# A change to a kernel

A Trainium2 kernel in raw Bass. Each change is traced through the code before it is run; then its result is given, and at the end why.

## The inputs

From the reference program:

~~~python
D_MODEL = 2048
BATCH = 1
SEQ = 256
DEPTH = 2
N_MIXERS = 4
EPS = 1e-6
SSM_D_INNER = 2 * D_MODEL
SSM_HEAD_DIM = 64
SSM_N_HEADS = SSM_D_INNER // SSM_HEAD_DIM
SSM_N_GROUPS = 8
SSM_HEADS_PER_GROUP = SSM_N_HEADS // SSM_N_GROUPS
SSM_D_STATE = 128
SSM_CONV = 4
SSM_CHUNK = 128
SSM_CONV_DIM = SSM_D_INNER + 2 * SSM_N_GROUPS * SSM_D_STATE
SSM_IN_DIM = SSM_D_INNER + SSM_CONV_DIM + SSM_N_HEADS
NSA_N_HEADS = 16
NSA_HEAD_DIM = D_MODEL // NSA_N_HEADS
NSA_KV_GROUPS = 4
NSA_HEADS_PER_GROUP = NSA_N_HEADS // NSA_KV_GROUPS
NSA_KV_DIM = NSA_KV_GROUPS * NSA_HEAD_DIM
NSA_CMP_STRIDE = 16
NSA_CMP_BLOCK = 2 * NSA_CMP_STRIDE
NSA_CMP_HIDDEN = 256
NSA_SEL_BLOCK = 64
NSA_TOP_N = 16
NSA_WINDOW = 512
NSA_Q_BLOCK = 32
NSA_IN_DIM = NSA_N_HEADS * NSA_HEAD_DIM + 6 * NSA_KV_DIM + 3 * NSA_N_HEADS
NSA_FORCE = 1e4
GDN_QK_HEADS = 16
GDN_V_HEADS = 32
GDN_HEAD_DIM = 128
GDN_KEY_DIM = GDN_QK_HEADS * GDN_HEAD_DIM
GDN_VAL_DIM = GDN_V_HEADS * GDN_HEAD_DIM
GDN_CONV = 4
~~~

The reference program's inputs, by name, type and shape:

~~~text
x: float32 [1, 256, 2048]
mix_norm: float32 [2, 2048]
ffn_norm: float32 [2, 2048]
ssm_w_in: float32 [1, 2048, 10304]
ssm_conv_w: float32 [1, 4, 6144]
ssm_conv_b: float32 [1, 6144]
ssm_dt_bias: float32 [1, 64]
ssm_a_log: float32 [1, 64]
ssm_d: float32 [1, 64]
ssm_norm: float32 [1, 4096]
ssm_w_out: float32 [1, 4096, 2048]
nsa_w_in: float32 [1, 2048, 5168]
nsa_q_norm: float32 [1, 128]
nsa_k_norm: float32 [1, 128]
nsa_cmp_pos: float32 [1, 32, 128]
nsa_cmp_k_w1: float32 [1, 4096, 256]
nsa_cmp_k_w2: float32 [1, 256, 128]
nsa_cmp_v_w1: float32 [1, 4096, 256]
nsa_cmp_v_w2: float32 [1, 256, 128]
nsa_w_out: float32 [1, 2048, 2048]
gdn_w_in: float32 [0, 2048, 12352]
gdn_conv_w: float32 [0, 4, 8192]
gdn_a_log: float32 [0, 32]
gdn_dt_bias: float32 [0, 32]
gdn_norm: float32 [0, 128]
gdn_w_out: float32 [0, 4096, 2048]
sgu_w_in: float32 [0, 2048, 8192]
sgu_norm: float32 [0, 4096]
sgu_w_s: float32 [0, 16, 128, 128]
sgu_b_s: float32 [0, 16, 128]
sgu_w_out: float32 [0, 4096, 2048]
ffn_w_gu: float32 [2, 2048, 11264]
ffn_conv_w: float32 [2, 3, 5632]
ffn_conv_b: float32 [2, 5632]
ffn_w_down: float32 [2, 5632, 2048]
~~~

## The kernel

This version passes the check below. Parts that the changes do not touch are left out, as marked.

~~~python
from contextlib import ExitStack
import numpy as np
import concourse.bass as bass
from concourse import mybir
P = 128
T = 256
L = 128
D_TILES = 2048 // P
RING = 4
UNIT = 8
EPS = 1e-6
GROUPS = 8
GH = 8
HD = 64
XT_G = 4
HEADS = GROUPS * GH
S_TILES = XT_G * GROUPS
FFN_TILES = 5632 // P
KVG = 4
HPG = 4
NCMP = T // 16 - 1
CMP_L = 32
NEG = -1e30
FLOOR = -1e20
F32 = mybir.dt.float32
F32R = mybir.dt.float32r
ACT = mybir.ActivationFunctionType
ALU = mybir.AluOpType
AX = mybir.AxisListType
UNITS_OF = {16: [8, 8], 32: [8, 8, 8, 8], 44: [8, 7, 7, 8, 7, 7]}
CONST = {}
# ... lines 32 to 38 left out
N_CONST = _at
class Phase:
    def __init__(self, before, blocks, tiles, dram, first_tile=0, per_body=2):
        self.unit0 = before.unit0 + before.units if before else 0
        self.tile0 = before.tile0 + before.tiles if before else 0
        self.blocks, self.tiles, self.dram, self.first = blocks, tiles, dram, first_tile
        self.cuts = UNITS_OF[blocks]
        self.units = tiles * len(self.cuts)
        self.per_body = per_body
        self.body = per_body * len(self.cuts)
        self.n = tiles // per_body
        assert self.n == 1 or (self.body % RING == 0 and per_body % 2 == 0)
        self.sizes = [self.cuts[v % len(self.cuts)] for v in range(self.body)]
def trunk(nc, x_in, consts_in, head_in, w_ssm_in, w_ssm_out, w_gu0, w_gu1, w_down0, w_down1, w_nsa_in,
          w_cmp, w_cmp2, w_nsa_out, out):
    ph = {}
    last = None
    for name, blocks, tiles, dram, first, per in (
            ("dt", 16, 1, w_ssm_in, 0, 1), ("ssm", 16, 80, w_ssm_in, 1, 10), ("ssm_out", 32, 16, w_ssm_out, 0, 2),
            ("gu0", 16, 88, w_gu0, 0, 2), ("down0", 44, 16, w_down0, 0, 2),
            ("gates", 16, 1, w_nsa_in, 0, 1), ("kv", 16, 24, w_nsa_in, 1, 2), ("cmp", 32, 4, w_cmp, 0, 4),
            ("q", 16, 16, w_nsa_in, 25, 2), ("nsa_out", 16, 16, w_nsa_out, 0, 2),
            ("gu1", 16, 88, w_gu1, 0, 2), ("down1", 44, 16, w_down1, 0, 2)):
        last = ph[name] = Phase(last, blocks, tiles, dram, first, per)
    order = list(ph)
    unit_sizes = [n for name in order for n in ph[name].cuts * ph[name].tiles]
    ctx = ExitStack()
    with ctx:
        def sb(name, shape, dt=F32, on=None):
            return (on or ctx).enter_context(nc.sbuf_tensor(name, shape, dt))
        def sem(name):
            return ctx.enter_context(nc.semaphore(name))
        raw = sb("raw", [P, RING, UNIT * P])
        w_hi = sb("w_hi", [P, RING, UNIT * P], F32R)
        w_lo = sb("w_lo", [P, RING, UNIT * P], F32R)
        resid = sb("resid", [P, D_TILES, T])
        xn = sb("xn", [P, D_TILES, 2 * T], F32R)
        cst = sb("cst", [P, N_CONST])
        ones = sb("ones", [P, P])
        ident = sb("ident", [P, P])
        eps = sb("eps", [P, 1])
        cross = sb("cross", [P, 2, T])
        ssq = sb("ssq", [P, T])
        rstd = sb("rstd", [P, T])
        psq = sb("psq", [P, T])
        def col(name, i=0):
            a = CONST[name] + i
            return cst[:, a:a + 1]
        with ExitStack() as st:
            y_ssm = sb("y_ssm", [P, S_TILES, 2 * T], F32R, st)
            xf = sb("xf", [P, XT_G, T], F32, st)
            bc = sb("bc", [P, 2, T], F32, st)
            sz = sb("sz", [P, XT_G, T], F32, st)
            xdt = sb("xdt", [P, 2, XT_G * P], F32, st)
            xw = sb("xw", [P, XT_G * P], F32, st)
            sbt = sb("sbt", [P, 3 * L], F32, st)
            wcum = sb("wcum", [P, GH, 2, L], F32, st)
            cex = sb("cex", [P, GH, L], F32, st)
            yz = sb("yz", [P, XT_G, T], F32, st)
            grs = sb("grs", [P, T], F32, st)
            xpad = sb("xpad", [P, 3 + T], F32, st)
            cv = sb("cv", [P, T], F32, st)
            tk = sb("tk", [P, 5, HEADS], F32, st)
            hc = sb("hc", [HEADS, 2], F32, st)
            norm_a = [yz, sz]
        with ExitStack() as st:
            hid = sb("hid", [P, FFN_TILES, 2 * T], F32R, st)
            gpad = sb("gpad", [P, 2 + T], F32, st)
            gcv = sb("gcv", [P, T], F32, st)
            gact = sb("gact", [P, T], F32, st)
            up = sb("up", [P, T], F32, st)
            norm_f = [sb(f"norm_f{i}", [P, 4, T], F32, st) for i in range(2)]
        with ExitStack() as st:
            with ExitStack() as st2:
                cin = [sb(f"cin{i}", [P, CMP_L, 2 * KVG * NCMP], F32R, st2) for i in range(2)]
            o_nsa = sb("o_nsa", [P, D_TILES, 2 * T], F32R, st)
            kv = sb("kv", [P, 24, T], F32, st)
            q = sb("q", [P, D_TILES, T], F32, st)
            chid = sb("chid", [P, 4, KVG * NCMP], F32, st)
            w2 = sb("w2", [P, 4, P], F32, st)
            kvt = sb("kvt", [P, KVG, 4, P], F32, st)
            gate = sb("gate", [P, T], F32, st)
            gate_t = sb("gate_t", [P, 2, 48], F32, st)
            kcn = sb("kcn", [P, KVG * NCMP], F32, st)
            vcn = sb("vcn", [NCMP, KVG, P], F32, st)
            vcs = sb("vcs", [NCMP, P], F32, st)
            rq = sb("rq", [P, 2, D_TILES], F32, st)
            kqn = sb("kqn", [P, 1], F32, st)
            pr = sb("pr", [P, 2, 2, 3 * L], F32, st)
            prc = sb("prc", [P, 2, 2, NCMP + 1], F32, st)
            pt = sb("pt", [P, 2, 4 * L], F32, st)
            msk = sb("msk", [P, 3 * L], F32, st)
            mskc = sb("mskc", [P, 2, NCMP], F32, st)
            mx = sb("mx", [P, 2, 6], F32, st)
            nm = sb("nm", [P, 2, 6], F32, st)
            den = sb("den", [P, 2, 6], F32, st)
            cf = sb("cf", [P, 2, 6], F32, st)
            norm_n = [q[:, 0:4], q[:, 4:8]]
            cin_f = [q[:, 8 * i:8 * i + 8].rearrange("p a t -> p (a t)")[:, 0:CMP_L * KVG * NCMP].rearrange(
                "p (l g n) -> p l g n", l=CMP_L, g=KVG) for i in range(2)]
            ksq = [q[:, 2 * n:2 * n + 2].rearrange("p a t -> p (a t)") for n in range(4)]
            kcsq = q[:, 8, 0:KVG * NCMP]
            krs = [kv[:, 2 * n:2 * n + 2].rearrange("p a t -> p (a t)") for n in range(4)]
            keys = [kv[:, a:a + 2].rearrange("p a t -> p (a t)") for a in (8, 10, 16, 18)]
            krc = sb("krc", [P, KVG * NCMP], F32, st)
            qsq = [kv[:, 4 * i:4 * i + 4] for i in range(2)]
            q_st = kv[:, 0:4]
            v_st = kv[:, 6:8].rearrange("p a t -> p (a t)")
        ps = [ctx.enter_context(nc.psum_tensor(f"ps{i}", [P, 2 * T], F32)) for i in range(8)]
        cum_dram = nc.dram_tensor("cum_scratch", (HEADS, T), F32, kind="Internal").ap()
        raw_landed = [sem(f"raw_landed{i}") for i in range(RING)]
        unit_rounded = sem("unit_rounded")
        unit_split = sem("unit_split")
        unit_used = sem("unit_used")
        cross_copied = sem("cross_copied")
        tile_out = sem("tile_out")
        x_landed = [sem(f"x_landed{c}") for c in range(4)]
        consts_landed = sem("consts_landed")
        ones_set, ident_set, eps_set = sem("ones_set"), sem("ident_set"), sem("eps_set")
        ident_zero = sem("ident_zero")
        resid_step = sem("resid_step")
        sq_formed, ssq_step = sem("sq_formed"), sem("ssq_step")
        ssum_done, std_ready, rstd_ready = sem("ssum_done"), sem("std_ready"), sem("rstd_ready")
        norm_y, xn_rounded, xn_ready = sem("norm_y"), sem("xn_rounded"), sem("xn_ready")
        out_stored = sem("out_stored")
        dt_abs, dt_exp, dt_step = sem("dt_abs"), sem("dt_exp"), sem("dt_step")
        a_exp, cum_ready, ncum_ready = sem("a_exp"), sem("cum_ready"), sem("ncum_ready")
        wend_ready, cum_stored, tk_formed, tk_ready = sem("wend_ready"), sem("cum_stored"), sem("tk_formed"), sem("tk_ready")
        pad_set, conv_begun, conv_tap, conv_act = sem("pad_set"), sem("conv_begun"), sem("conv_tap"), sem("conv_act")
        z_act = sem("z_act")
        turned, xdt_ready, xw_ready, sbt_ready = sem("turned"), sem("xdt_ready"), sem("xw_ready"), sem("sbt_ready")
        cum_landed, ecum_ready, cum_masked, cex_ready = sem("cum_landed"), sem("ecum_ready"), sem("cum_masked"), sem("cex_ready")
        decay_ready, w_ready, state_done, state_ready = sem("decay_ready"), sem("w_ready"), sem("state_done"), sem("state_ready")
        xd_ready, y_done, yz_step, ysq_ready = sem("xd_ready"), sem("y_done"), sem("yz_step"), sem("ysq_ready")
        gss_done, gstd_ready, grs_ready = sem("gss_done"), sem("gstd_ready"), sem("grs_ready")
        yn_ready, y_rounded, y_ready = sem("yn_ready"), sem("y_rounded"), sem("y_ready")
        gpad_set, gconv_begun, gtap, gate_act = sem("gpad_set"), sem("gconv_begun"), sem("gtap"), sem("gate_act")
        h_formed, hid_rounded, hid_ready = sem("h_formed"), sem("hid_rounded"), sem("hid_ready")
        w2_landed, cin_formed, cin_rounded, cin_ready = sem("w2_landed"), sem("cin_formed"), sem("cin_rounded"), sem("cin_ready")
        chid_ready = sem("chid_ready")
        kcmp_done, vcmp_done, kcmp_out, vcmp_out = sem("kcmp_done"), sem("vcmp_done"), sem("kcmp_out"), sem("vcmp_out")
        ksq_ready, kss_done, kstd_ready, krs_ready, k_ready = sem("ksq_ready"), sem("kss_done"), sem("kstd_ready"), sem("krs_ready"), sem("k_ready")
        kqn_ready, vt_done, vt_ready = sem("kqn_ready"), sem("vt_done"), sem("vt_ready")
        gexp_ready, gsig_step, gt_done, gt_ready = sem("gexp_ready"), sem("gsig_step"), sem("gt_done"), sem("gt_ready")
        qsq_ready, qss_done, qstd_ready, rq_step = sem("qsq_ready"), sem("qss_done"), sem("qstd_ready"), sem("rq_step")
        floor_set, mask_zero, mask_ready = sem("floor_set"), sem("mask_zero"), sem("mask_ready")
        cmp_masked, cmp_max = sem("cmp_masked"), sem("cmp_max")
        staged, scores_done, masked, nm_ready, exp_done = sem("staged"), sem("scores_done"), sem("masked"), sem("nm_ready"), sem("exp_done")
        den_step, cf_ready, probs_ready, turned_p, pt0_ready = sem("den_step"), sem("cf_ready"), sem("probs_ready"), sem("turned_p"), sem("pt0_ready")
        o_done, pt1_ready, o_rounded, o_ready = sem("o_done"), sem("pt1_ready"), sem("o_rounded"), sem("o_ready")
        def loop(eng, first, n, body):
            if n - first == 1:
                body(first)
            elif n > first:
                with eng.Fori(first, n) as i:
                    body(i)
        def bodies(eng, p, body):
            loop(eng, 0, p.n - 1, lambda i: body(i, (p.sizes * 3)[RING:]))
            end = p.unit0 + p.units - p.body + RING
            body(p.n - 1, [unit_sizes[w] if w < len(unit_sizes) else 0 for w in range(end, end + p.body)])
        block = ctx.enter_context(nc.Block())
        @block.sync
        def _(sp):
            def load(p):
                per_tile = len(p.cuts)
                def body(i):
                    for v in range(p.body):
                        w = p.unit0 + v + i * p.body
                        slot = (p.unit0 + v) % RING
                        if not isinstance(w, int) or w >= RING:
                            sp.wait_ge(unit_split, w - RING + 1)
                        m = i * p.per_body + (v // per_tile + p.first)
                        c0, n = sum(p.cuts[:v % per_tile]), p.sizes[v]
                        sp.dma_start(raw[:, slot, 0:n * P], p.dram[m, :, c0 * P:(c0 + n) * P]).then_inc(raw_landed[slot], 16)
                body(0)
                loop(sp, 1, p.n, body)
            for name in order:
                load(ph[name])
            p = ph["down1"]
            def store(m):
                sp.wait_ge(tile_out, p.tile0 + 1 + m)
                sp.dma_start(out[:, m], resid[:, m]).then_inc(out_stored, 16)
            loop(sp, 0, D_TILES, store)
            sp.wait_ge(out_stored, 16 * D_TILES)
        @block.scalar
        def _(act):
            for c in range(4):
                act.dma_start(resid[:, 4 * c:4 * c + 4], x_in[:, 4 * c:4 * c + 4]).then_inc(x_landed[c], 16)
            act.dma_start(cst[:], consts_in).then_inc(consts_landed, 16)
            act.dma_start(hc[:], head_in).then_inc(consts_landed, 16)
            def round_unit(c, n, i=0, step=0):
                if not n:
                    return
                w, slot = c + i * step, c % RING
                act.wait_ge(raw_landed[slot], (c // RING + 1) * 16 + i * (step * 16 // RING))
                if c >= RING:
                    act.wait_ge(unit_used, w - RING + 1)
                act.activation(w_hi[:, slot, 0:n * P], raw[:, slot, 0:n * P], ACT.Copy).then_inc(unit_rounded, 1)
            def take_cross(p, i, k, n=T):
                t = p.tile0 + k + i * p.per_body
                act.wait_ge(unit_used, p.unit0 + (k + 1) * len(p.cuts) + i * p.body)
                act.activation(cross[:, (p.tile0 + k) % 2, 0:n], ps[(p.tile0 + k) % 2][:, n:2 * n], ACT.Copy).then_inc(cross_copied, 1)
            def stream_norm(n, scratch):
                act.wait_ge(ssum_done, n + 1)
                act.activation(rstd[:], ps[2][:, 0:T], ACT.Sqrt, scale=1.0 / (D_TILES * P), bias=eps[:]).then_inc(std_ready, 1)
                for k in range(4):
                    act.wait_ge(norm_y, 4 * n + k + 1)
                    act.activation(xn[:, 4 * k:4 * k + 4, 0:T], scratch[k % 2][:], ACT.Copy).then_inc(xn_rounded, 1)
            for w in range(RING):
                round_unit(w, unit_sizes[w])
            act.wait_ge(eps_set, 1)
            act.wait_ge(consts_landed, 32)
            stream_norm(0, norm_a)
            def dt_body(i, nxt):
                p = ph["dt"]
                round_unit(p.unit0 + RING, nxt[0])
                round_unit(p.unit0 + RING + 1, nxt[1])
                take_cross(p, 0, 0)
                act.activation(hc[:, 1:2], hc[:, 1:2], ACT.Exp).then_inc(a_exp, 1)
                act.wait_ge(tile_out, 1)
                act.activation(wcum[0:HEADS, 1], wcum[0:HEADS, 0], ACT.Abs).then_inc(dt_abs, 1)
                act.wait_ge(dt_abs, 1)
                act.activation(wcum[0:HEADS, 1], wcum[0:HEADS, 1], ACT.Exp, scale=-1.0).then_inc(dt_exp, 1)
                act.wait_ge(cum_ready, 2)
                act.activation(wcum[0:HEADS, 6], wcum[0:HEADS, 5], ACT.Copy, scale=-1.0).then_inc(ncum_ready, 1)
                act.activation(wcum[0:HEADS, 7, 0], wcum[0:HEADS, 5, 0], ACT.Exp, scale=-1.0,
                               bias=wcum[0:HEADS, 5, 0, L - 1:L]).then_inc(wend_ready, 1)
            bodies(act, ph["dt"], dt_body)
            def conv_first(p, g, k, c):
                n = 6 * g + c
                act.wait_ge(tile_out, p.tile0 + k + 1 + g * p.per_body)
                act.wait_ge(conv_act, n)
                act.activation(cv[:], xpad[:, 3:3 + T], ACT.Identity, scale=cst[:, bass.ds(n * 4 + (CONST["ssm_conv_w"] + 3), 1)],
                               bias=cst[:, bass.ds(n + CONST["ssm_conv_b"], 1)]).then_inc(conv_begun, 1)
            def conv_silu(g, c):
                dst = xf[:, c] if c < XT_G else bc[:, c - XT_G]
                act.wait_ge(conv_tap, 3 * (6 * g + c) + 3)
                if c < XT_G:
                    act.wait_ge(xd_ready, g)
                else:
                    act.wait_ge(cex_ready, g)
                act.wait_ge(turned, g)
                act.activation(dst, cv[:], ACT.Silu).then_inc(conv_act, 1)
            def z_silu(g, t):
                act.wait_ge(tile_out, ph["ssm"].tile0 + 7 + t + g * ph["ssm"].per_body)
                act.activation(sz[:, t], sz[:, t], ACT.Silu).then_inc(z_act, 1)
            def scan_sbt(g):
                act.wait_ge(turned, g + 1)
                act.activation(sbt[:], ps[4][:, 0:3 * L], ACT.Copy).then_inc(sbt_ready, 1)
            def scan_ecum(g):
                act.wait_ge(cum_landed, 16 * (g + 1))
                act.activation(cex[:], wcum[:, :, 1], ACT.Exp).then_inc(ecum_ready, 1)
            def scan_decay(g):
                act.wait_ge(cum_masked, g + 1)
                for h in range(GH):
                    for c in range(2):
                        last = act.activation(wcum[:, h, c], wcum[:, h, c], ACT.Exp, bias=tk[:, 2 + c, bass.ds(g * GH + h, 1)])
                last.then_inc(decay_ready, 1)
            def scan_state(g):
                act.wait_ge(state_done, g + 1)
                act.activation(xw[:], ps[5][:], ACT.Copy).then_inc(state_ready, 1)
            def scan_square(g):
                act.wait_ge(yz_step, 2 * g + 2)
                act.activation(xdt[:].rearrange("p c n -> p (c n)"), yz[:].rearrange("p a t -> p (a t)"), ACT.Square).then_inc(ysq_ready, 1)
            def scan_std(g):
                act.wait_ge(gss_done, g + 1)
                act.activation(grs[:], ps[5][:, 0:T], ACT.Sqrt, scale=1.0 / (XT_G * P), bias=eps[:]).then_inc(gstd_ready, 1)
            def scan_round(g):
                act.wait_ge(yn_ready, g + 1)
                act.activation(y_ssm[:, bass.ds(g * XT_G, XT_G), 0:T], yz[:], ACT.Copy).then_inc(y_rounded, 1)
            def ssm_body(g, nxt, scan=True):
                p = ph["ssm"]
                for v in range(p.body):
                    round_unit(p.unit0 + RING + v, nxt[v], g, p.body)
                    k = v // 2
                    if v % 2:
                        take_cross(p, g, k)
                        if k < 6:
                            conv_first(p, g, k, k)
                    elif 1 <= k <= 6:
                        conv_silu(g, k - 1)
                    elif k >= 7:
                        z_silu(g, k - 7)
                    if scan:
                        for at, stage in SCAN_ACT:
                            if at == v:
                                stage(g - 1)
                    elif v == 11:
                        act.wait_ge(tk_formed, 1)
                        act.activation(tk[:], ps[3][:, 0:5 * HEADS].rearrange("p (a h) -> p a h", a=5), ACT.Copy).then_inc(tk_ready, 1)
                z_silu(g, 3)
            SCAN_ACT = ((1, scan_sbt), (2, scan_ecum), (4, scan_decay), (6, scan_state), (11, scan_square),
                        (13, scan_std), (15, scan_round))
            p = ph["ssm"]
            ssm_body(0, (p.sizes * 3)[RING:], scan=False)
            loop(act, 1, p.n - 1, lambda g: ssm_body(g, (p.sizes * 3)[RING:]))
            end = p.unit0 + p.units - p.body + RING
            ssm_body(p.n - 1, unit_sizes[end:end + p.body])
            for _, stage in SCAN_ACT:
                stage(GROUPS - 1)
            def out_tiles(p):
                per = len(p.cuts)
                def body(i, nxt):
                    for v in range(p.body):
                        round_unit(p.unit0 + RING + v, nxt[v], i, p.body)
                        if v % per == per - 1:
                            take_cross(p, i, v // per)
                bodies(act, p, body)
            def ffn(l, p_gu, p_down):
                stream_norm(1 + 2 * l, norm_f)
                def body(j, nxt):
                    jj = j + l * FFN_TILES
                    for v in range(4):
                        round_unit(p_gu.unit0 + RING + v, nxt[v], j, 4)
                        if v == 1:
                            take_cross(p_gu, j, 0)
                            act.wait_ge(tile_out, p_gu.tile0 + 1 + 2 * j)
                            act.wait_ge(gate_act, jj)
                            act.activation(gcv[:], gpad[:, 2:2 + T], ACT.Identity,
                                           scale=cst[:, bass.ds(j * 3 + (CONST["ffn_conv_w"] + 3 * l * FFN_TILES + 2), 1)],
                                           bias=cst[:, bass.ds(j + (CONST["ffn_conv_b"] + l * FFN_TILES), 1)]).then_inc(gconv_begun, 1)
                        if v == 2:
                            act.wait_ge(gtap, jj * 2 + 2)
                            act.wait_ge(h_formed, jj)
                            act.activation(gact[:], gcv[:], ACT.Silu).then_inc(gate_act, 1)
                        if v == 3:
                            take_cross(p_gu, j, 1)
                            act.wait_ge(h_formed, jj + 1)
                            act.activation(hid[:, bass.ds(j, 1), 0:T], up[:].rearrange("p (o t) -> p o t", o=1), ACT.Copy).then_inc(hid_rounded, 1)
                bodies(act, p_gu, body)
                out_tiles(p_down)
            out_tiles(ph["ssm_out"])
            ffn(0, ph["gu0"], ph["down0"])
            def plain_tiles(p, body_extra=None):
                per = len(p.cuts)
                def body(i, nxt):
                    for v in range(p.body):
                        round_unit(p.unit0 + RING + v, nxt[v], i, p.body)
                        if v % per == per - 1:
                            take_cross(p, i, v // per)
                bodies(act, p, body)
            stream_norm(2, norm_n)
            act.dma_start(w2[:], w_cmp2).then_inc(w2_landed, 16)
            plain_tiles(ph["gates"])
            act.wait_ge(tile_out, ph["gates"].tile0 + 1)
            act.activation(gate[:], gate[:], ACT.Exp, scale=-1.0).then_inc(gexp_ready, 1)
            plain_tiles(ph["kv"])
            for i in range(2):
                act.wait_ge(cin_formed, i + 1)
                act.activation(cin[i][:, :, 0:KVG * NCMP], cin_f[i].rearrange("p l g n -> p l (g n)"),
                               ACT.Copy).then_inc(cin_rounded, 1)
            p = ph["cmp"]
            end = p.unit0 + RING
            for v in range(p.body):
                round_unit(end + v, unit_sizes[end + v])
                if v % 4 == 3:
                    k = v // 4
                    take_cross(p, 0, k, KVG * NCMP)
                    act.wait_ge(tile_out, p.tile0 + k + 1)
                    act.activation(chid[:, k], chid[:, k], ACT.Silu).then_inc(chid_ready, 1)
            act.wait_ge(cin_ready, 2)
            for n in range(4):
                act.activation(ksq[n], keys[n], ACT.Square).then_inc(ksq_ready, 1)
            for g in range(KVG):
                act.wait_ge(vt_done, g + 1)
                act.activation(kvt[:, g].rearrange("p a d -> p (a d)"), ps[2 + g][:], ACT.Copy).then_inc(vt_ready, 1)
            act.wait_ge(kcmp_done, 1)
            act.activation(kcsq, ps[6][:, 0:KVG * NCMP], ACT.Square).then_inc(ksq_ready, 1)
            for n in range(4):
                act.wait_ge(kss_done, n + 1)
                act.activation(krs[n], ps[2 + n][:], ACT.Sqrt, scale=1.0 / P, bias=eps[:]).then_inc(kstd_ready, 1)
            act.wait_ge(kss_done, 5)
            act.activation(krc[:], ps[6][:, P:P + KVG * NCMP], ACT.Sqrt, scale=1.0 / P, bias=eps[:]).then_inc(kstd_ready, 1)
            plain_tiles(ph["q"])
            for n in range(4):
                act.wait_ge(tile_out, ph["q"].tile0 + 4 * n + 4)
                if n == 0:
                    act.wait_ge(k_ready, 5)
                if n >= 2:
                    act.wait_ge(qss_done, n - 1)
                act.activation(qsq[n % 2], q[:, 4 * n:4 * n + 4], ACT.Square).then_inc(qsq_ready, 1)
            act.wait_ge(qss_done, 4)
            act.activation(rq[:], ps[2][:, 0:2 * D_TILES].rearrange("p (c h) -> p c h", c=2), ACT.Sqrt, scale=1.0 / P,
                           bias=eps[:]).then_inc(qstd_ready, 1)
            def exps(g, h):
                u = h % 2
                act.wait_ge(nm_ready, g * HPG + (h + 1))
                for b in range(3):
                    for c in range(2):
                        rows = prc[:, u, c, 0:NCMP] if b == 0 else pr[:, u, b - 1, 0:L] if c == 0 else pr[:, u, b - 1, L:3 * L]
                        last = act.activation(rows, rows, ACT.Exp, scale=rq[:, c, bass.ds(g * HPG + h, 1)],
                                              bias=nm[:, u, 2 * b + c:2 * b + c + 1], accum_out=den[:, u, 2 * b + c:2 * b + c + 1])
                last.then_inc(exp_done, 1)
            def pt0_copy(g, h):
                act.wait_ge(turned_p, g * HPG + (h + 1))
                act.wait_ge(o_done, g * HPG + h)
                act.activation(pt[:, 0, 0:3 * L], ps[6][:, 0:3 * L], ACT.Copy)
                act.activation(pt[0:NCMP, 0, 3 * L:4 * L], ps[6][0:NCMP, 3 * L:4 * L], ACT.Copy).then_inc(pt0_ready, 1)
            def o_round(g, h):
                act.wait_ge(o_done, g * HPG + (h + 1))
                act.activation(o_nsa[:, bass.ds(g * HPG + h, 1), 0:T], ps[h % 2][:, 0:T].rearrange("p (o t) -> p o t", o=1),
                               ACT.Copy).then_inc(o_rounded, 1)
            def attend(g):
                exps(g, 0)
                exps(g, 1)
                pt0_copy(g, 0)
                exps(g, 2)
                o_round(g, 0)
                pt0_copy(g, 1)
                exps(g, 3)
                o_round(g, 1)
                pt0_copy(g, 2)
                o_round(g, 2)
                pt0_copy(g, 3)
                o_round(g, 3)
            loop(act, 0, KVG, attend)
            out_tiles(ph["nsa_out"])
            ffn(1, ph["gu1"], ph["down1"])
        @block.tensor
        def _(pe):
            def gemm_unit(p, i, v, x, n=T):
                per = len(p.cuts)
                k0, slot = sum(p.cuts[:v % per]), (p.unit0 + v) % RING
                k, t = v // per, p.tile0 + v // per
                acc = ps[t % 2]
                if v % per == 0 and (t >= 2 or not isinstance(i, int)):
                    pe.wait_ge(tile_out, t - 1 + i * p.per_body)
                pe.wait_ge(unit_split, p.unit0 + v + 1 + i * p.body)
                for b in range(p.sizes[v]):
                    kb = k0 + b
                    hi, lo = w_hi[:, slot, b * P:(b + 1) * P], w_lo[:, slot, b * P:(b + 1) * P]
                    if kb:
                        pe.matmul(acc[:, n:2 * n], lo, x[:, kb, 0:n], start=False, stop=False)
                    mm = pe.matmul(acc[:, 0:2 * n], hi, x[:, kb, 0:2 * n], start=(kb == 0), stop=(kb == p.blocks - 1))
                    if kb == 0:
                        mm = pe.matmul(acc[:, n:2 * n], lo, x[:, kb, 0:n], start=False, stop=False)
                mm.then_inc(unit_used, 1)
            def stream_norm(n):
                pe.wait_ge(ssq_step, D_TILES * (n + 1))
                pe.matmul(ps[2][:, 0:T], ones[:], ssq[:], start=True, stop=True).then_inc(ssum_done, 1)
            def gemm_first(n, p, x=None):
                for v in range(p.body):
                    if v < 2:
                        pe.wait_ge(xn_ready, 4 * n + 2 * v + 2)
                    gemm_unit(p, 0, v, xn)
            def gemm(p, x, first=0, n=T):
                def body(i):
                    for v in range(p.body):
                        gemm_unit(p, i, v, x, n)
                loop(pe, first, p.n, body)
            pe.wait_ge(ones_set, 1)
            stream_norm(0)
            gemm_first(0, ph["dt"])
            pe.wait_ge(ident_set, 1)
            def turn_dt():
                pe.wait_ge(ncum_ready, 1)
                pe.wait_ge(wend_ready, 1)
                for a, src in enumerate((wcum[0:HEADS, 4, 0], wcum[0:HEADS, 4, 1], wcum[0:HEADS, 6, 0], wcum[0:HEADS, 6, 1],
                                         wcum[0:HEADS, 7, 0])):
                    mm = pe.transpose(ps[3][:, a * HEADS:(a + 1) * HEADS], src, ident[0:HEADS, 0:HEADS])
                mm.then_inc(tk_formed, 1)
            def scan_turn(g):
                pe.wait_ge(conv_act, 6 * g + 6)
                pe.wait_ge(tk_ready, 1)
                pe.wait_ge(xdt_ready, g)
                pe.wait_ge(sbt_ready, g)
                for c in range(2):
                    cut = slice(c * L, (c + 1) * L)
                    for t in range(XT_G):
                        pe.transpose(ps[2 + c][:, t * P:(t + 1) * P], xf[:, t, cut], ident[:])
                    pe.matmul(ps[4][:, cut], bc[:, 0, cut], bc[:, 1, cut], start=True, stop=True)
                pe.transpose(ps[4][:, 2 * L:3 * L], bc[:, 0, 0:L], ident[:]).then_inc(turned, 1)
            def scan_state(g):
                pe.wait_ge(xw_ready, g + 1)
                pe.wait_ge(sbt_ready, g + 1)
                pe.wait_ge(gstd_ready, g)
                pe.matmul(ps[5][:], sbt[:, 2 * L:3 * L], xw[:], start=True, stop=True).then_inc(state_done, 1)
            def scan_y(g):
                pe.wait_ge(w_ready, g + 1)
                pe.wait_ge(state_ready, g + 1)
                pe.wait_ge(cex_ready, g + 1)
                pe.wait_ge(yz_step, 2 * g)
                for h in range(GH):
                    y = ps[6 + h // 4][HD * (h % 2):HD * (h % 2 + 1), (h // 2 % 2) * T:(h // 2 % 2 + 1) * T]
                    xh = slice(h * HD, (h + 1) * HD)
                    pe.matmul(y[:, 0:L], xdt[:, 0, xh], wcum[:, h, 0], start=True, stop=True)
                    pe.matmul(y[:, L:T], xdt[:, 1, xh], wcum[:, h, 1], start=True, stop=False)
                    mm = pe.matmul(y[:, L:T], xw[:, xh], cex[:, h], start=False, stop=True)
                mm.then_inc(y_done, 1)
            def scan_sumsq(g):
                pe.wait_ge(ysq_ready, g + 1)
                sq = xdt[:].rearrange("p c n -> p (c n)")
                for t in range(XT_G):
                    mm = pe.matmul(ps[5][:, 0:T], ones[:], sq[:, t * T:(t + 1) * T], start=(t == 0), stop=(t == XT_G - 1))
                mm.then_inc(gss_done, 1)
            p = ph["ssm"]
            SCAN_PE = ((0, scan_turn), (4, scan_state), (8, scan_y), (12, scan_sumsq))
            def ssm_body(g, scan=True):
                for v in range(p.body):
                    gemm_unit(p, g, v, xn)
                    if scan:
                        for at, stage in SCAN_PE:
                            if at == v:
                                stage(g - 1)
                    elif v == 9:
                        turn_dt()
            ssm_body(0, scan=False)
            loop(pe, 1, p.n, ssm_body)
            for _, stage in SCAN_PE:
                stage(GROUPS - 1)
            pe.wait_ge(y_ready, GROUPS)
            gemm(ph["ssm_out"], y_ssm)
            def ffn(l, p_gu, p_down):
                stream_norm(1 + 2 * l)
                gemm_first(1 + 2 * l, p_gu)
                gemm(p_gu, xn, first=1)
                pe.wait_ge(hid_ready, (l + 1) * FFN_TILES)
                gemm(p_down, hid)
            ffn(0, ph["gu0"], ph["down0"])
            stream_norm(2)
            gemm_first(2, ph["gates"])
            gemm(ph["kv"], xn)
            for v in range(ph["cmp"].body):
                if v % 8 == 0:
                    pe.wait_ge(cin_ready, v // 8 + 1)
                gemm_unit(ph["cmp"], 0, v, cin[v // 8], KVG * NCMP)
            for g in range(KVG):
                for a in range(4):
                    tile = (12, 20)[a // 2] + g
                    mm = pe.transpose(ps[2 + g][:, a * P:(a + 1) * P], kv[:, tile, (a % 2) * L:(a % 2 + 1) * L], ident[:])
                mm.then_inc(vt_done, 1)
            pe.wait_ge(w2_landed, 16)
            pe.wait_ge(chid_ready, 4)
            for m in range(2):
                mm = pe.matmul(ps[6][:, 0:KVG * NCMP], w2[:, m], chid[:, m], start=(m == 0), stop=(m == 1))
            mm.then_inc(kcmp_done, 1)
            for g in range(KVG):
                for m in range(2):
                    mm = pe.matmul(ps[7][0:NCMP, g * P:(g + 1) * P], chid[:, 2 + m, g * NCMP:(g + 1) * NCMP], w2[:, 2 + m],
                                   start=(m == 0), stop=(m == 1))
            mm.then_inc(vcmp_done, 1)
            for n in range(4):
                pe.wait_ge(ksq_ready, n + 1)
                pe.wait_ge(vt_ready, n + 1)
                pe.matmul(ps[2 + n][:], ones[:], ksq[n], start=True, stop=True).then_inc(kss_done, 1)
            pe.wait_ge(ksq_ready, 5)
            pe.matmul(ps[6][:, P:P + KVG * NCMP], ones[:], kcsq, start=True, stop=True).then_inc(kss_done, 1)
            pe.wait_ge(gsig_step, 2)
            pe.wait_ge(vcmp_out, 1)
            for c in range(2):
                mm = pe.transpose(ps[7][:, c * 48:(c + 1) * 48], gate[0:48, c * L:(c + 1) * L], ident[0:48, 0:48])
# ... lines 590 to 613 left out
            def turn_probs(g, h):
                u = h % 2
                pe.wait_ge(probs_ready, g * HPG + (h + 1))
                pe.wait_ge(pt0_ready, g * HPG + h)
                pe.wait_ge(pt1_ready, g * HPG + h)
                for b in range(2):
                    for a in range(3):
                        pe.transpose(ps[6 + b][:, a * L:(a + 1) * L], pr[:, u, b, a * L:(a + 1) * L], ident[:])
                    mm = pe.transpose(ps[6 + b][0:NCMP, 3 * L:4 * L], prc[:, u, b, 0:NCMP], ident[:])
                mm.then_inc(turned_p, 1)
            def outputs(g, h):
                o = ps[h % 2]
                pe.wait_ge(pt0_ready, g * HPG + (h + 1))
                pe.wait_ge(pt1_ready, g * HPG + (h + 1))
                pe.wait_ge(o_ready, g * HPG + (h + 1))
                for b in range(2):
                    pe.matmul(o[:, 0:T], v_st[:, 2 * b * P:(2 * b + 1) * P], pt[:, b, 0:T], start=(b == 0), stop=False)
                    pe.matmul(o[:, L:T], v_st[:, (2 * b + 1) * P:(2 * b + 2) * P], pt[:, b, T:3 * L], start=False, stop=False)
                for c in range(2):
                    mm = pe.matmul(o[:, c * L:(c + 1) * L], vcs[:], pt[0:NCMP, c, 3 * L:4 * L], start=False, stop=(c == 1))
                mm.then_inc(o_done, 1)
# ... lines 635 to 648 left out
            pe.wait_ge(tile_out, ph["q"].tile0 + D_TILES)
            loop(pe, 0, KVG, attend)
            pe.wait_ge(o_ready, 2 + D_TILES)
            gemm(ph["nsa_out"], o_nsa)
            ffn(1, ph["gu1"], ph["down1"])
        @block.vector
        def _(dve):
            TT, TS, STT = dve.tensor_tensor, dve.tensor_scalar, dve.scalar_tensor_tensor
            def split_unit(c, n, i=0, step=0):
                if not n:
                    return
                w, slot = c + i * step, c % RING
                dve.wait_ge(unit_rounded, w + 1)
                TT(w_lo[:, slot, 0:n * P], raw[:, slot, 0:n * P], w_hi[:, slot, 0:n * P].bitcast(F32), ALU.subtract).then_inc(unit_split, 1)
            def tile_sum(p, i, k, dst, n=T):
                dve.wait_ge(cross_copied, p.tile0 + k + 1 + i * p.per_body)
                TT(dst, ps[(p.tile0 + k) % 2][:, 0:n], cross[:, (p.tile0 + k) % 2, 0:n], ALU.add).then_inc(tile_out, 1)
            def stream_norm(n, scratch):
# ... lines 667 to 670 left out
                def rest(k):
                    dve.wait_ge(xn_rounded, 4 * n + k + 1)
                    TT(xn[:, 4 * k:4 * k + 4, T:2 * T], scratch[k % 2][:], xn[:, 4 * k:4 * k + 4, 0:T].bitcast(F32), ALU.subtract).then_inc(xn_ready, 1)
# ... lines 674 to 694 left out
                def link(ins):
                    step[0] += 1
                    ins.then_inc(dt_step, 1)
                    dve.wait_ge(dt_step, step[0])
# ... lines 699 to 719 left out
            def conv_tile(p, g, k):
                n = 6 * g + k
                dve.wait_ge(conv_tap, 3 * n)
                tile_sum(p, g, k, xpad[:, 3:3 + T])
                dve.wait_ge(conv_begun, n + 1)
                for j in (2, 1, 0):
                    STT(cv[:], xpad[:, j:j + T], cst[:, bass.ds(n * 4 + (CONST["ssm_conv_w"] + j), 1)], cv[:], ALU.mult, ALU.add).then_inc(conv_tap, 1)
                    if j:
                        dve.wait_ge(conv_tap, 3 * n + (3 - j))
            def per_head(a, g):
                return tk[:, a, bass.ds(g * GH, GH)].unsqueeze(2).broadcast_to([P, GH, HD])
            def scan_xdt(g):
                dve.wait_ge(turned, g + 1)
                dve.wait_ge(tk_ready, 1)
                dve.wait_ge(gss_done, g)
                for c in range(2):
                    last = TT(xdt[:, c].rearrange("p (h d) -> p h d", h=GH), ps[2 + c][:].rearrange("p (h d) -> p h d", h=GH), per_head(c, g), ALU.mult)
                last.then_inc(xdt_ready, 1)
                dve.wait_ge(xdt_ready, g + 1)
                TT(xw[:].rearrange("p (h d) -> p h d", h=GH), xdt[:, 0].rearrange("p (h d) -> p h d", h=GH), per_head(4, g), ALU.mult).then_inc(xw_ready, 1)
            def scan_w(g):
                dve.wait_ge(decay_ready, g + 1)
                dve.wait_ge(sbt_ready, g + 1)
                for c in range(2):
                    last = TT(wcum[:, :, c], wcum[:, :, c], sbt[:, c * L:(c + 1) * L].unsqueeze(1).broadcast_to([P, GH, L]), ALU.mult)
                last.then_inc(w_ready, 1)
            def scan_yz(g):
                dve.wait_ge(y_done, g + 1)
                dve.wait_ge(xd_ready, g + 1)
                for b in range(2):
                    pair = yz[:, 2 * b:2 * b + 2].rearrange("p a t -> p (a t)")
                    last = TT(pair, ps[6 + b][:], pair, ALU.add)
                last.then_inc(yz_step, 1)
                dve.wait_ge(yz_step, 2 * g + 1)
                dve.wait_ge(z_act, 4 * g + 4)
                TT(yz[:], yz[:], sz[:], ALU.mult).then_inc(yz_step, 1)
            def scan_norm(g):
                dve.wait_ge(gstd_ready, g + 1)
                dve.reciprocal(grs[:], grs[:]).then_inc(grs_ready, 1)
                dve.wait_ge(grs_ready, g + 1)
                for t in range(XT_G):
                    last = STT(yz[:, t], yz[:, t], cst[:, bass.ds(g * XT_G + (CONST["ssm_norm"] + t), 1)], grs[:], ALU.mult, ALU.mult)
                last.then_inc(yn_ready, 1)
            def scan_rest(g):
                dve.wait_ge(y_rounded, g + 1)
                TT(y_ssm[:, bass.ds(g * XT_G, XT_G), T:2 * T], yz[:], y_ssm[:, bass.ds(g * XT_G, XT_G), 0:T].bitcast(F32), ALU.subtract).then_inc(y_ready, 1)
            SCAN_DVE = ((1, scan_xdt), (5, scan_w), (10, scan_yz), (14, scan_norm), (15, scan_rest))
            p = ph["ssm"]
            def ssm_body(g, nxt, scan=True):
                for v in range(p.body):
                    split_unit(p.unit0 + RING + v, nxt[v], g, p.body)
                    k = v // 2
                    if v % 2 and k < 6:
                        conv_tile(p, g, k)
                    if scan:
                        for at, stage in SCAN_DVE:
                            if at == v:
                                stage(g - 1)
                    if v % 2 and k >= 6:
                        tile_sum(p, g, k, sz[:, k - 6])
            dve.wait_ge(pad_set, 1)
            ssm_body(0, (p.sizes * 3)[RING:], scan=False)
            loop(dve, 1, p.n - 1, lambda g: ssm_body(g, (p.sizes * 3)[RING:]))
            end = p.unit0 + p.units - p.body + RING
            ssm_body(p.n - 1, unit_sizes[end:end + p.body])
            for _, stage in SCAN_DVE:
                stage(GROUPS - 1)
            def out_tiles(p):
                per = len(p.cuts)
                def body(i, nxt):
                    for v in range(p.body):
                        split_unit(p.unit0 + RING + v, nxt[v], i, p.body)
                        if v % per == per - 1:
                            k = v // per
                            t = (p.tile0 + k) % 2
                            m = i * p.per_body + k
                            row = resid[:, bass.ds(m, 1)].rearrange("p o t -> p (o t)")
                            dve.wait_ge(cross_copied, p.tile0 + k + 1 + i * p.per_body)
                            TT(row, row, cross[:, t], ALU.add).then_inc(resid_step, 1)
                            dve.wait_ge(resid_step, RESID[p.tile0] + k + 1 + i * p.per_body)
                            TT(row, ps[t][:, 0:T], row, ALU.add).then_inc(tile_out, 1)
                bodies(dve, p, body)
            RESID = {ph[a].tile0: D_TILES * n for n, a in enumerate(("ssm_out", "down0", "nsa_out", "down1"))}
# ... lines 803 to 806 left out
                def body(j, nxt):
                    jj = j + l * FFN_TILES
                    for v in range(4):
                        split_unit(p_gu.unit0 + RING + v, nxt[v], j, 4)
                        if v == 1:
                            dve.wait_ge(gtap, jj * 2)
                            tile_sum(p_gu, j, 0, gpad[:, 2:2 + T])
                            dve.wait_ge(gconv_begun, jj + 1)
                            for a in (1, 0):
                                STT(gcv[:], gpad[:, a:a + T], cst[:, bass.ds(j * 3 + (CONST["ffn_conv_w"] + 3 * l * FFN_TILES + a), 1)],
                                    gcv[:], ALU.mult, ALU.add).then_inc(gtap, 1)
                                if a:
                                    dve.wait_ge(gtap, jj * 2 + 1)
                        if v == 3:
                            dve.wait_ge(hid_ready, jj)
                            tile_sum(p_gu, j, 1, up[:])
                            dve.wait_ge(tile_out, p_gu.tile0 + 2 + j * 2)
                            dve.wait_ge(gate_act, jj + 1)
                            TT(up[:], up[:], gact[:], ALU.mult).then_inc(h_formed, 1)
                            dve.wait_ge(hid_rounded, jj + 1)
                            row = hid[:, bass.ds(j, 1)].rearrange("p o t -> p (o t)")
                            TT(row[:, T:2 * T], up[:], row[:, 0:T].bitcast(F32), ALU.subtract).then_inc(hid_ready, 1)
# ... lines 829 to 832 left out
            def plain_tiles(p, dst):
                per = len(p.cuts)
                def body(i, nxt):
                    for v in range(p.body):
                        split_unit(p.unit0 + RING + v, nxt[v], i, p.body)
                        if v % per == per - 1:
                            tile_sum(p, i, v // per, dst(i * p.per_body + v // per))
                bodies(dve, p, body)
            stream_norm(2, norm_n)
# ... lines 842 to 907 left out
            def normalise(g, h):
                u = h % 2
                H = g * HPG + h
# ... lines 911 to 924 left out
            def pt1_copy(g, h):
                dve.wait_ge(turned_p, g * HPG + (h + 1))
                dve.wait_ge(o_done, g * HPG + h)
                dve.tensor_copy(pt[:, 1, 0:3 * L], ps[7][:, 0:3 * L])
                dve.tensor_copy(pt[0:NCMP, 1, 3 * L:4 * L], ps[7][0:NCMP, 3 * L:4 * L]).then_inc(pt1_ready, 1)
            def o_rest(g, h):
                dve.wait_ge(o_rounded, g * HPG + (h + 1))
                row = o_nsa[:, bass.ds(g * HPG + h, 1)].rearrange("p o t -> p (o t)")
                TT(row[:, T:2 * T], ps[h % 2][:, 0:T], row[:, 0:T].bitcast(F32), ALU.subtract).then_inc(o_ready, 1)
            def attend(g):
# ... lines 935 to 949 left out
                o_rest(g, 3)
            loop(dve, 0, KVG, attend)
            out_tiles(ph["nsa_out"])
            ffn(1, ph["gu1"], ph["down1"])
        @block.gpsimd
        def _(pool):
# ... lines 956 to 960 left out
            def stream_squares(n, p):
                def ready(m):
                    if p is None:
                        pool.wait_ge(x_landed[m // 4], 16)
                    else:
                        pool.wait_ge(tile_out, p.tile0 + 1 + m)
                def add(m):
                    ready(m)
                    row = resid[:, bass.ds(m, 1)].rearrange("p o t -> p (o t)")
                    pool.wait_ge(ssq_step, D_TILES * n + m)
                    pool.tensor_tensor(psq[:], row, row, ALU.mult).then_inc(sq_formed, 1)
                    pool.wait_ge(sq_formed, (D_TILES - 1) * n + m)
                    pool.tensor_tensor(ssq[:], ssq[:], psq[:], ALU.add).then_inc(ssq_step, 1)
# ... lines 974 to 978 left out
                else:
                    loop(pool, 1, D_TILES, add)
            stream_squares(0, None)
            pool.wait_ge(cum_ready, 2)
# ... lines 983 to 985 left out
            def scan(g):
# ... lines 987 to 993 left out
                def mask(c):
                    return pool.affine_select(out=wcum[:, :, c], in_=wcum[:, :, c], compare_op=ALU.is_ge, fill=NEG, base=0,
                                              pattern=[[0, GH], [1, L]], channel_multiplier=-1)
# ... lines 997 to 999 left out
                mask(1).then_inc(cum_masked, 1)
            loop(pool, 0, GROUPS, scan)
            stream_squares(1, ph["ssm_out"])
            stream_squares(2, ph["down0"])
# ... lines 1004 to 1015 left out
            def stage(g):
                pool.wait_ge(o_done, g * HPG)
                pool.tensor_copy(q_st, q[:, bass.ds(g * HPG, HPG)])
                pool.tensor_copy(v_st, kvt[:, bass.ds(g, 1)].rearrange("p o a d -> p (o a d)"))
                pool.tensor_copy(vcs[:], vcn[:, bass.ds(g, 1)].rearrange("p o d -> p (o d)")).then_inc(staged, 1)
            loop(pool, 0, KVG, stage)
            stream_squares(3, ph["nsa_out"])
def blocks_of(w, order=None):
    k, m = w.shape[0] // P, w.shape[1] // P
    b = w.reshape(k, P, m, P).transpose(2, 1, 0, 3).reshape(m, P, k * P)
    return np.ascontiguousarray(b if order is None else b[order])
def padded(w):
    return np.concatenate([w, np.zeros((w.shape[0], P - w.shape[1]), w.dtype)], axis=1)
def columns(v):
    return np.moveaxis(v.reshape(v.shape[:-1] + (-1, P)), -1, 0).reshape(P, -1)
def kernel(**inputs):
    import concourse.bacc as bacc
    from concourse.bass_utils import run_bass_kernel_spmd
    a = {k: np.asarray(v) for k, v in inputs.items()}
# ... lines 1035 to 1075 left out
    args = {k: nc.dram_tensor(k, v.shape, mybir.dt.from_np(v.dtype), kind="ExternalInput").ap() for k, v in arrays.items()}
    out = nc.dram_tensor("out", (P, D_TILES, T), F32, kind="ExternalOutput").ap()
# ... lines 1078 to 1082 left out
~~~

## The check

Each version is built for the chip and then run in the instruction-level simulator with its race detector on. The run must end, and the outputs must be finite and agree with the reference within bounds. A version can fail by a data race, a semaphore race, a deadlock, NaN or inf, wrong values, a read of memory that it has not written, or a refusal by the build. The simulator fills memory that was never written with NaN and refuses most reads of bytes that still belong to an earlier tile.

## Change 1, to the kernel above

~~~diff
--- before.py
+++ after.py
@@ -187,10 +187,12 @@
         den_step, cf_ready, probs_ready, turned_p, pt0_ready = sem("den_step"), sem("cf_ready"), sem("probs_ready"), sem("turned_p"), sem("pt0_ready")
         o_done, pt1_ready, o_rounded, o_ready = sem("o_done"), sem("pt1_ready"), sem("o_rounded"), sem("o_ready")
         def loop(eng, first, n, body):
-            if n - first == 1:
+            if n > first:
                 body(first)
-            elif n > first:
-                with eng.Fori(first, n) as i:
+            if n - first == 2:
+                body(first + 1)
+            elif n - first > 2:
+                with eng.Fori(first + 1, n) as i:
                     body(i)
         def bodies(eng, p, body):
             loop(eng, 0, p.n - 1, lambda i: body(i, (p.sizes * 3)[RING:]))
@@ -210,8 +212,7 @@
                         m = i * p.per_body + (v // per_tile + p.first)
                         c0, n = sum(p.cuts[:v % per_tile]), p.sizes[v]
                         sp.dma_start(raw[:, slot, 0:n * P], p.dram[m, :, c0 * P:(c0 + n) * P]).then_inc(raw_landed[slot], 16)
-                body(0)
-                loop(sp, 1, p.n, body)
+                loop(sp, 0, p.n, body)
             for name in order:
                 load(ph[name])
             p = ph["down1"]
~~~

### Trace

1. The diff, hunk by hunk.
   - `loop`: any non-empty range now runs `body(first)` with a Python integer. Two trips become two integer calls, and longer ranges become one integer call plus `Fori(first + 1, n)`. It reaches every `loop` caller on the five engines, `bodies`, `attend`, `scan`, `stage` and `store` included. No buffer, bank, semaphore or shape is edited, only the type of the first index.
   - `load`: `body(0)` and `loop(sp, 1, p.n, body)` become `loop(sp, 0, p.n, body)`. It touches `raw` and `raw_landed`.

2. Trip counts. For `n - first == 1`, `body(first)` runs and neither later branch does. For 2, `first` and `first + 1` run. For 16 (`store`), integer 0 runs and then `Fori(1, 16)`. For an empty range nothing runs. Each index is visited once, in order.

3. Does `load` change? Its phases have n of 1 (dt, gates, cmp), 8 (ssm, ssm_out, down0, q, nsa_out, down1), 12 (kv) and 44 (gu0, gu1). For n = 1, `body(0)` runs once as before. For n = 8, `body(0)` runs and then `Fori(1, 8)`, which is the old sequence. `w >= RING` skips waits only for units 0 to 3, the fresh slots. The sync queue is unaltered.

4. Do integer indices alter round and split units? `round_unit` tests `c >= RING`, where `c` is the base, not the index. In `bodies` c is at least 4, so the wait stays. At i = 1 in ssm, v = 0: c = 6, w = 26, slot 2, and the landed value is (1+1)*16 + 1*(20*16//4) = 112. Unit 26 is the seventh load of slot 2, and 7*16 = 112. The sizes list is unchanged, since the same lambda passes it. These waits close.

5. Are the slices `bass.ds(g * GH + h, 1)` safe with an integer? `ssm_body(0, ...)` and the final bodies already give integers to that form. `store(0)` uses `out[:, m]` and `resid[:, m]` with the same index on both sides. Parts of `attend`, `scan` and `stream_squares` are left out, so their own index handling stays open.

6. Which body tests the type of its index? `gemm_unit`: `if v % per == 0 and (t >= 2 or not isinstance(i, int))`, guarding `pe.wait_ge(tile_out, t - 1 + i * p.per_body)`. Here `t = p.tile0 + v // per` leaves i out. Only dt (tile0 = 0) and ssm (tile0 = 1) have t below 2. dt has i = 0 and an empty bank.

7. ssm on the tensor queue: `ssm_body(0, scan=False)`, then `loop(pe, 1, p.n, ssm_body)`. Before, i was a register from 1 on, so v = 0 waited for tile_out >= 0 + 10. Now the peeled call has i = 1 as an integer and t = 1, so both halves of the test fail and the wait vanishes. The tile started is number 11, in ps[1]. Its predecessor there is tile 9 (k = 8 of body 0), whose sum raises tile_out to 10. At i = 2 the register restores the wait, and other v have t >= 2.

8. Does another wait order tile 9's readers before tile 11's first matmul? PE at v = 0, i = 1 waits for unit_split >= 2+0+1+20 = 23, so unit 22 must be split.
   - DVE in body 0 splits unit 6+v, so unit 22 falls at v = 16. Tile 9's `tile_sum(p, g, k, sz[:, k - 6])` comes at v = 17, after the split of unit 23. The increment to 23 precedes that read.
   - ACT rounds unit 22 at v = 16. `take_cross` for k = 8, the read of `ps[1][:, n:2 * n]`, comes at v = 17 after rounding unit 23.

9. Do PE's preceding units close it? At v = 18, t = 10 waits for tile_out >= 9, which covers tile 8 in ps[0] only. Units 20 and 21 need unit_split 21 and 22, both earlier. In body 1 `scan_turn` is issued only after `gemm_unit` for v = 0. So no semaphore path runs from tile 9's cross copy or sum to `start=(kb == 0)` on ps[1].

10. The consequence: the tensor engine may write `acc[:, 0:2 * n]` in ps[1] while ScalarE or VectorE reads tile 9 from it. The Trainium skill's PSUM page says that engines on one bank and quadrant are not arbitrated and that collisions raise an error with wrong data. The accesses are unordered on every schedule, whether or not the timing overwrites a value.

11. Could a deadlock come first? A wait was removed and none was added, and the increments are unchanged in number and order. Wrong values in `sz` for that tile are possible but depend on timing, so they rank below the unordered access. Forecast: the race detector reports ps[1], between tile 11's first matmul and tile 9's readers.

Verdict before the run: it fails with a data race (chance of passing: 4 in 100).

### Result

The version failed with a data race.

~~~text
PsumBankConflict: PSUM bank conflict (core 0): PE WRITE(ps1) and the earlier Activation READ(ps1) both use PSUM bank 1, partitions 0-31, and nothing orders them: the earlier instruction is Activation instruction #65 and engine PE is only synchronized with Activation instructions through #62.
Prior Instruction I-1128 : ACT Activation wait:S[unit_used]>=20 out=[dt.float32@cross_set+256:[[512, 128], [1, 256]]] in=[dt.float32@ps1_set+256:[[512, 128], [1, 256]], 0, 1, 0] func=ActivationFunctionType.Copy  update:S[cross_copied]++1
Current Instruction I-3581 :  PE Matmult wait:S[unit_split]>=23 out=[dt.float32@ps1_set:[[512, 128], [1, 512]]] in=[dt.float32r@xn_set:[[8192, 128], [1, 512]], dt.float32r@w_hi_set+2048:[[4096, 128], [1, 128]]] start_tensor_calc=True stop_tensor_calc=False tile_size=(128, 128) tile_position=(0, 0) 
~~~

## Trying a fix

Step 7 found this fault: the PE `Matmult` waiting for `unit_split` >= 23 opens tile 11 in ps1, and the Activation read behind `unit_used` >= 20 is tile 9's. The guard must test `t + i * p.per_body`, keeping the integer peel.

~~~diff
--- before.py
+++ after.py
@@ -463,5 +463,5 @@
                 k, t = v // per, p.tile0 + v // per
                 acc = ps[t % 2]
-                if v % per == 0 and (t >= 2 or not isinstance(i, int)):
+                if v % per == 0 and (not isinstance(i, int) or t + i * p.per_body >= 2):
                     pe.wait_ge(tile_out, t - 1 + i * p.per_body)
                 pe.wait_ge(unit_split, p.unit0 + v + 1 + i * p.body)
~~~

For i = 1 in ssm the guard now sees 1 + 10 = 11, so `tile_out` >= 10 is awaited again; that increment follows tile 9's sum, which itself follows its cross copy. Tiles 0 and 1 still start without a wait. No increment or buffer changes, and the awaited count was already used before the change. The remaining risk is an index-type test or integer slice in left-out parts of `attend`, `scan` or `stream_squares`, which seems small. Chance of passing: 92 in 100.

The patched version passed the check.

The run confirms that the guard, once it counts the trip, orders tile 11's opening behind tile 9's two readers; the patched version was not run on a chip. The patch cures the fault: it restores the wait that the kernel had before the change, adds no other order, and keeps both hunks of the change. The guard in `load` already tests the full `w`, so it needs no mending.

## Why change 1 failed

A bank may be opened for a new tile that overwrites its previous tile only after every reader of that previous tile is done. `gemm_unit` gets that from its wait on `tile_out`, which VectorE raises only after its own sum and, through `cross_copied`, after ScalarE's copy. Before the change a register index kept the wait.

On a chip the skill's PSUM page threatens `PSUM_COLLISION` and spoiled data if the accesses meet, which depends on timing.

The trace in hindsight. The forecast was right. Steps 6 to 9 decided it: the type test, the lost wait, and the proof that no other wait covers tile 9's readers. One statement is too wide: step 3's "The sync queue is unaltered". The load sequence is the same, but `loop(sp, 0, D_TILES, store)` on that queue now runs store 0 as an integer and then `Fori(1, 16)`, as step 2 itself says; the order of stores is kept. Step 5 left `attend`, `scan` and `stream_squares` open because their lines are partly left out; the patched version keeps the new `loop` and settles that doubt for the simulator.

To carry over. When a loop trip is peeled from a register index to a Python integer, look for `isinstance(i, int)` guards in every body it reaches, and check that the guard's arithmetic counts the index before it skips a wait.
